# A change to a kernel

A Trainium2 kernel in raw Bass. Each change is traced through the code before it is run; then its result is given, and at the end why.

## The inputs

From the reference program:

~~~python
D_MODEL = 1024
BATCH = 1
SEQ = 512
DEPTH = 1
CHUNK = 64
HEAD_DIM = 64
D_RWKV = 512
D_ATT = 512
D_MIX = D_RWKV + D_ATT
N_RWKV_HEADS = D_RWKV // HEAD_DIM
N_ATT_HEADS = D_ATT // HEAD_DIM
LORA_W = 64
LORA_A = 64
N_LEFT_CHUNKS = 8
BAND = (N_LEFT_CHUNKS + 1) * CHUNK
REL_CLIP = 128
N_REL = CHUNK + REL_CLIP
RMS_EPS = 1e-6
GN_EPS = 64e-5
D_SHIFT = 4 * D_RWKV + LORA_W + LORA_A
D_IN = D_SHIFT + 4 * D_ATT
D_MIX_2 = D_MODEL
SSD_WIDTH = D_MIX_2 // 2
SSD_HEAD_DIM = 64
SSD_HEADS = SSD_WIDTH // SSD_HEAD_DIM
SSD_GROUPS = 2
SSD_STATE = 128
SSD_CONV = 4
SSD_CHUNK = 128
ATTN_WIDTH = D_MIX_2 // 4
ATTN_HEAD_DIM = 64
ATTN_HEADS = ATTN_WIDTH // ATTN_HEAD_DIM
ATTN_BLOCK = 128
CONV_WIDTH = D_MIX_2 - SSD_WIDTH - ATTN_WIDTH
CONV_KERNEL = 31
XBC_WIDTH = SSD_WIDTH + 2 * SSD_GROUPS * SSD_STATE
D_IN_2 = SSD_WIDTH + XBC_WIDTH + SSD_HEADS + 3 * ATTN_WIDTH + ATTN_HEADS + 2 * CONV_WIDTH
N_EXPERT_GROUPS = 4
EXPERTS_PER_GROUP = 8
TOP_K = 2
D_EXPERT = 512
def setup_inputs(seed=0):
    out = dict(first_inputs(seed))
    for name, value in second_inputs(seed + 1).items():
        if name != "x":
            out[name + "_2"] = value
    return out
def setup_inputs(seed=0):
    import zlib
    import numpy as np
    out = dict(_drawn_inputs(seed))
    spreads = {}
    factors = {'b_ada': 3.905,
     'w2': 4.417,
     'k_k': 8.0,
     'k_a': 5.31,
     'lnx_g': 4.336,
     'lnx_b': 8.0,
     'q_norm_g': 8.0,
     'k_norm_g': 8.0,
     'rel_bias': 5.151,
     'norm_mix_g_2': 6.496,
     'ssd_conv_b_2': 7.637,
     'ssd_d_2': 200.0,
     'ssd_norm_g_2': 7.919,
     'fox_f_bias_2': 3.531,
     'fox_norm_g_2': 8.0,
     'cm_conv_b_2': 8.0,
     'cm_ln_g_2': 8.0,
     'cm_ln_b_2': 8.0,
     'norm_ffn_g_2': 5.35,
     'b_router_group_2': 8.0,
     'b_router_expert_2': 8.0,
     'final_norm_g_2': 22.637}
    for name, (base, spread) in spreads.items():
        noise = np.random.default_rng([zlib.crc32(name.encode()), seed]).standard_normal(out[name].shape)
        drawn = base * np.exp(spread * noise) if base else spread * noise
        out[name] = jnp.asarray(drawn.astype(out[name].dtype))
    for name, factor in factors.items():
        out[name] = (out[name] * factor).astype(out[name].dtype)
    return out
~~~

## The kernel

This version passes the check below. Parts that the changes do not touch are left out, as marked.

~~~python
import concourse.bass as bass
from concourse import mybir
from contextlib import ExitStack
P = 128
SEQ, DM = 512, 1024
TT = SEQ // P
KD = DM // P
HD = 64
PAIRS = 4
D_RWKV = 512
N_REL = 192
REL_CLIP, REL_BACK = 128, 63
# ... lines 13 to 60 left out
def build_program(nc, A):
    fp32, i32, u32 = mybir.dt.float32, mybir.dt.int32, mybir.dt.uint32
    ALU, ACT, AX = mybir.AluOpType, mybir.ActivationFunctionType, mybir.AxisListType
    MUL, ADD, SUB, MAX, MIN = ALU.mult, ALU.add, ALU.subtract, ALU.max, ALU.min
    V, S, G, T = nc.vector, nc.scalar, nc.gpsimd, nc.tensor
    ctx = ExitStack()
    with ctx:
# ... lines 68 to 71 left out
        X = sb("X", [P, TT, DM])
        hT = sb("hT", [P, KD, SEQ])
        yT = sb("yT", [P, KD, SEQ])
        cols = sb("cols", [P, NCOLS])
        ident = sb("ident", [P, P])
# ... lines 77 to 84 left out
            def take(self, *shape):
                n = 1
                for d in shape:
                    n *= d
                assert self.at + n <= 36864, (self.at, n)
                a = arena[:, self.at:self.at + n]
                self.at += n
                if len(shape) == 2:
                    a = a.rearrange("p (a b) -> p a b", b=shape[1])
                elif len(shape) == 3:
                    a = a.rearrange("p (a b c) -> p a b c", b=shape[1], c=shape[2])
                return a
# ... lines 97 to 105 left out
        fills, fill_at = [], {}
# ... lines 107 to 115 left out
        def plan(name, by):
            if name in held:
                b = held[name]
                free_banks[0].append(b)
            else:
                b = free_bank()
            bank_of.append(b)
            bank_before.append(last_on[b])
            last_on[b] = len(fills)
            fill_at[name] = len(fills)
            fills.append((name, by))
# ... lines 127 to 133 left out
        for k in range(EARLY):
            plan(("hT", 0, k), "act" if k % 2 else "dve")
        for k in range(EARLY, KD):
            plan(("hT", 0, k), "act" if k % 2 else "dve")
# ... lines 138 to 228 left out
        def plan_hT(i, t):
            plan(("hT", i, t, 0), "dve")
            plan(("hT", i, t, 1), "act")
# ... lines 232 to 239 left out
        for t, half in OUT0:
# ... lines 241 to 272 left out
        for n in range(TT):
            plan(("xtok", n), "dve")
        plan(("z", 0), "act")
        for n in range(2):
            plan(("cb", n), "dve")
        for n in range(2):
            plan(("btok", n), "act")
        plan(("fnorm",), "act")
        plan(("cmean",), "dve")
        for c in range(2):
            plan(("st", c), "dve")
        plan(("z", 1), "act")
        plan(("cvar",), "act")
        plan(("st", 2), "dve")
        for i in range(4):
            if i < 2:
                plan(("z", i + 2), "act")
# ... lines 290 to 295 stand in the diff
        plan(("slots",), "dve")
        plan(("places",), "dve")
        given = {"act": {}, "dve": {}}
        for name, by in fills:
            given[by][name] = len(given[by]) + 1
        filled = sem("psum_filled")
        emptied = {"act": sem("psum_emptied_by_act"), "dve": sem("psum_emptied_by_dve")}
        pe_next, empty_next = [0], {"act": [1], "dve": [1]}
        class Own:
            def __init__(self, eng, name):
                self.eng, self.sem, self.n = eng, sem(name), 0
            def done(self, ins):
                self.n += 1
                ins.then_inc(self.sem, 1)
                self.eng.wait_ge(self.sem, self.n)
        def fill(name, ahead=0):
            n = pe_next[0] + ahead
            assert fills[n][0] == name, (fills[n], name)
            if bank_before[n] is not None:
                old, by = fills[bank_before[n]]
                T.wait_ge(emptied[by], given[by][old])
            return banks[bank_of[n]]
        def begin(name):
            n = fill_at[name]
# ... lines 320 to 323 left out
        def full(ins):
            ins.then_inc(filled, 1)
            pe_next[0] += 1
        def take(eng, name):
            eng.wait_ge(filled, fill_at[name] + 1)
            return banks[bank_of[fill_at[name]]]
        def empty(eng, by, ins, name):
            assert given[by][name] == empty_next[by][0], name
            empty_next[by][0] += 1
            ins.then_inc(emptied[by], 1)
            eng.wait_ge(emptied[by], given[by][name])
        def wait_emptied(eng, name):
            by = fills[fill_at[name]][1]
            eng.wait_ge(emptied[by], given[by][name])
# ... lines 338 to 373 left out
        modc = [modc01[:, 0:KD], modc01[:, KD:2 * KD]] + [tiny(KD) for _ in range(4)]
        AB = [tiny(KD) for _ in range(3)]
        ss, rstd = tiny(TT), tiny(TT)
# ... lines 377 to 390 left out
        s_xn = sem("xn_made")
# ... lines 392 to 452 left out
        xn_tiles = [[arena[:, 28672 + t * DM:28672 + (t + 1) * DM] for t in range(TT)],
# ... lines 454 to 475 left out
        b3 = lambda a, n=P: a.rearrange("p (c t) -> p c t", t=n)
        CH = lambda c: slice(c * P, (c + 1) * P)
        def sp_block1(sp):
            sp.dma_start(cols[:, :], A["cols"]).then_inc(s_cols, 16)
            sp.dma_start(X[:, :, :], A["x"][0].rearrange("(t p) d -> p t d", p=P)).then_inc(s_x, 16)
# ... lines 481 to 497 left out
            for n, name in enumerate(chunk_fill):
                if n >= NRING:
                    sp.wait_ge(filled, fill_at[chunk_fill[n - NRING]] + 1)
# ... lines 501 to 514 left out
        def pool_block1(eng):
# ... lines 516 to 526 left out
            done(G.memset(ident[:, :], 0.0))
# ... lines 528 to 540 left out
            done(G.affine_select(out=ident[:, :], in_=ident[:, :], compare_op=ALU.not_equal, fill=1.0,
# ... lines 542 to 560 left out
            done(G.tensor_copy(ident_half[0:64], ident[0:64, 0:HD]))
            done(G.tensor_copy(ident_half[64:128], ident[64:128, HD:P]))
# ... lines 563 to 572 left out
            def mod_cols(i, at):
                eng.dma_start(modc[i], mod_dram[at:at + DM].rearrange("(p k) -> p k", k=KD)).then_inc(s_modld, 16)
            bias_load(1)
            for p in range(PAIRS):
                eng.wait_ge(s_lt, 2 * p + 2)
                for l in range(1, LEVELS - 1):
                    if l > 2:
                        eng.wait_ge(filled, fill_at[("W", p, l - 2)] + 1)
                    done(G.tensor_tensor(Lfc[l % 2], LTc, level_up[:, l:l + 1, 0:HD].to_broadcast([P, 8, HD]), MUL))
                    eng.sem_inc(s_lf, 1)
                mod_io(1 + p)
                if not p:
# ... lines 585 to 587 left out
                    done(G.tensor_copy(er[0:8, 0:383], er[0:8, 383:384].to_broadcast([8, 383])))
                    done(G.tensor_copy(er[0:8, 575:ERL], er[0:8, 574:575].to_broadcast([8, ERL - 575])))
                    eng.dma_start(er_dram, er[0:8, 0:ERL].unsqueeze(1).to_broadcast([8, COPIES, ERL])).then_inc(s_biasst, 16)
# ... lines 591 to 595 left out
            eng.wait_ge(filled, fill_at[("Y", PAIRS - 1)] + 1)
# ... lines 597 to 603 left out
            eng.wait_ge(s_biasld, 16 * 8)
            done(G.memset(bias[0:64, :, 448:512], -NEG))
            eng.sem_inc(s_const, 1)
        def act_norm(i):
            for t in range(TT):
                last = S.activation(xn[:, t, :], X[:, t, :], ACT.Square, accum_out=ss[:, t:t + 1])
            act.done(last)
            act.done(S.activation(rstd, ss, ACT.Ln, scale=1.0 / DM, bias=eps_rms))
            act.done(S.activation(rstd, rstd, ACT.Exp, scale=-0.5))
            S.sem_inc(s_sq_rows, 1)
        s_sq_rows = sem("row_norms_made")
        NORM0 = 1
        def act_norm_tile(i, t, junk):
            S.wait_ge(s_blk1, TT * (i - 1) + t + 1)
            act.done(S.activation(junk, X[:, t, :], ACT.Square, accum_out=ss[:, t:t + 1]))
            act.done(S.activation(rstd[:, t:t + 1], ss[:, t:t + 1], ACT.Ln, scale=1.0 / DM, bias=eps_rms))
            act.done(S.activation(rstd[:, t:t + 1], rstd[:, t:t + 1], ACT.Exp, scale=-0.5))
# ... lines 621 to 626 stand in the diff
                                    bias=modc[2 * i][:, k:k + 1])
            empty(S, "act", last, ("hT", i, t, 1))
        def act_norm_tiles(i, junk, before_last=None):
# ... lines 630 to 657 stand in the diff
                ins = T.matmul(bank[:, :], yT[:, k, CH(t)], w_outs[i][:, k, 512 * half:512 * half + 512],
                               start=first and not m, stop=last and m == len(ks) - 1)
            if last:
                full(ins)
        def pe_out(i, before_tile, first_tile=None, after_tile=None):
            for t in range(TT):
                before_tile(t)
                if not t and first_tile is not None:
                    first_tile()
                    continue
                for half in range(2):
                    pe_out_part(i, t, half, fill(("out", i, t, half)), range(KD), True, True)
                    if t and not half:
                        pe_hT_tile(i + 1, t - 1)
                if t > 1 and after_tile is not None:
                    after_tile(t - 2)
# ... lines 674 to 678 left out
        def dve_norm(i):
            V.wait_ge(s_sq_rows, i + 1)
            for t in range(TT):
                last = V.tensor_scalar(xn[:, t, :], X[:, t, :], rstd[:, t:t + 1], None, MUL)
            dve.done(last)
            V.sem_inc(s_xn, 1)
        def dve_gain(i, gain):
            dve.done(V.scalar_tensor_tensor(AB[i], modc[2 * i + 1], 1.0,
                                            cols[:, COL_AT[gain]:COL_AT[gain] + KD], ADD, MUL))
        def pe_norm(i, ks):
            T.wait_ge(s_xn, i + 1)
            for k in ks:
                bank = fill(("hT", i, k))
                for t in range(TT):
                    last = T.transpose(bank[:, CH(t)], xn[:, t, k::KD], ident[:, :])
                full(last)
        def dve_hT(i):
            for k in range(0, KD, 2):
                bank = take(V, ("hT", i, k))
                empty(V, "dve", V.tensor_scalar(hT[:, k, :], bank[:, :], AB[i][:, k:k + 1],
                                                modc[2 * i][:, k:k + 1], MUL, ADD), ("hT", i, k))
# ... lines 700 to 710 left out
        def pe_proj(name, rows=P, wait_hT=False):
            bank = fill(name)
            w = chunk_ready(name)
            for k in range(KD):
                if wait_hT:
                    wait_emptied(T, ("hT", 0, k))
                last = T.matmul(bank[0:rows, :], w[:, k, 0:rows], hT[:, k, :], start=k == 0, stop=k == KD - 1)
            full(last)
        def pe_rows(name, src):
            bank = fill(name)
            w = chunk_ready(name)
            for t in range(TT):
                for k in range(KD):
                    last = T.matmul(bank[:, CH(t)], src[:, k, CH(t)], w[:, k, :], start=k == 0, stop=k == KD - 1)
            full(last)
        BK = lambda m: slice(m * HD, (m + 1) * HD)
        def gram_low(p):
            two = []
            for h in range(2):
                two.append(fill(("gram", p, h, 0), h))
            for c in range(TT):
                for q in range(2):
                    for h in range(2):
                        r = slice(64 * h, 64 * h + 64)
                        last = T.matmul(two[h][64 * q:64 * q + 64, BK(c)], alr[p % 2][r, c, 0, BK(q)],
# ... lines 736 to 738 left out
        def gram_up(p, j, i, src):
            two = [fill(("gram", p, h, j), h) for h in range(2)]
            for u in range(2):
                c = 2 * i + u
                for h in range(2):
                    r = slice(64 * h, 64 * h + 64)
                    last = T.matmul(two[h][:, 256 * u:256 * u + 256], src[r, CH(c)],
# ... lines 746 to 755 left out
        def pe_block1(eng):
            eng.wait_ge(s_cact, 1)
            def lora(p):
                for name, r in ((("zw", p), 0), (("za", p), 64)):
                    full(T.matmul(fill(name)[:, :], w2sb[r:r + 64, CH(p)], TW[r:r + 64, :], start=True, stop=True))
# ... lines 761 to 779 left out
            for k in range(KD):
                for h in range(2):
                    last = T.matmul(banks[ADA_BANK][64 * h:64 * h + 64, 2 * k:2 * k + 2], mod_row[:, k::KD], ident[:, 32 * h::64], start=True, stop=True)
# ... lines 783 to 797 left out
            for p in range(PAIRS):
                q = p + 1 if p + 1 < PAIRS else None
                ada_k, va_quarter = [0], [0]
                def va_rows(count):
                    for _ in range(0 if q else count):
# ... lines 803 to 807 left out
                        for k in range(KD):
                            last = T.matmul(bank[:, CH(t)], hT[:, k, CH(t)], w[:, k, :], start=k == 0, stop=k == KD - 1)
# ... lines 810 to 816 left out
                for c in range(TT):
                    bank = fill(("tok", p, c))
                    for i, src in enumerate((alr[p % 2][:, c, 0, :], t_b[:, CH(c)], t_k2[:, CH(c)], sh[:, 2, CH(c)])):
                        last = T.transpose(bank[:, CH(i)], src, ident[:, :])
# ... lines 821 to 883 left out
                for c in range(TT):
                    for h in range(2):
                        last = T.matmul(bank[64 * h:64 * h + 64, CH(c)], tok[:, c, 0, h * HD:(h + 1) * HD],
# ... lines 887 to 890 left out
                def out_chunk(c, bank):
                    for h in range(2):
                        o = bank[64 * h:64 * h + 64, CH(c)]
# ... lines 894 to 899 left out
                for c in range(TT):
# ... lines 901 to 909 left out
                    if c + 1 < TT:
                        bank = fill(("S", p, c))
                        if c:
                            T.matmul(bank[:, 0:P], ident[:, :], Sb[:, c - 1, :], start=True, stop=False)
# ... lines 914 to 933 left out
            def scores(p, t):
# ... lines 935 to 937 left out
                two = [fill(("score", p, t, h), h) for h in range(2)]
                for h in range(2):
                    r = slice(64 * h, 64 * h + 64)
                    full(T.matmul(two[h][:, 0:n], qns[r, p % 2, CH(t)], kns[r, p % 2, 0:n], start=True, stop=True))
            def turn_probs(i, p, t):
                for h in range(2):
                    eng.wait_ge(s_prob, 2 * i + h + 1)
                    bank = fill(("PT", p, t, h))
                    for j in range(t + 1):
                        last = T.transpose(bank[:, CH(j)], sc[:, 2 * (i % 2) + h, CH(j)], ident[:, :])
                    full(last)
            def out_rows(i, p, t):
# ... lines 950 to 952 left out
                for j in range(t + 1):
                    for h in range(2):
                        last = T.matmul(bank[64 * h:64 * h + 64, 0:P], va[:, j, (2 * p + h) * HD:(2 * p + h + 1) * HD],
                                        PTs[:, 2 * (i % 2) + h, CH(j)], start=j == 0, stop=j == t)
                full(last)
            def proj_part(name, bank, ks):
                w = chunk_ready(name)
                for k in ks:
                    last = T.matmul(bank[:, :], w[:, k, :], hT[:, k, :], start=k == 0, stop=k == KD - 1)
# ... lines 962 to 1007 left out
            def values_and_dt(t):
                for half in range(2):
                    wait_emptied(eng, ("hT", 1, t, half))
                bank = fill(("fvd", t))
                for k in range(KD):
                    last = T.matmul(bank[:, 0:FVD], hT[:, k, CH(t)], fv_w[:, k, :], start=k == 0, stop=k == KD - 1)
# ... lines 1014 to 1024 left out
        def act_block1(eng):
# ... lines 1026 to 1032 left out
            def proj_raw(p, n):
# ... lines 1034 to 1036 left out
                empty(S, "act", S.activation(raw[:, item % 2, 1:513], bank[:, :], ACT.Copy), ("proj", p, PROJ_ORDER[n]))
            def va_out(n):
                bank = take(S, ("va", n))
                empty(S, "act", S.activation(va[:, :, CH(n)], b3(bank[:, :]), ACT.Copy), ("va", n))
            eng.wait_ge(s_first_in, 1)
            for k in range(1, KD, 2):
                bank = take(S, ("hT", 0, k))
                empty(S, "act", S.activation(hT[:, k, :], bank[:, :], ACT.Identity, scale=AB[0][:, k:k + 1],
                                             bias=modc[0][:, k:k + 1]), ("hT", 0, k))
            bank = take(S, ("wa",))
            empty(S, "act", S.activation(raw[:, 0, 1:513], bank[:, :], ACT.Copy), ("wa",))
# ... lines 1048 to 1091 left out
            for p in range(PAIRS):
                q = p + 1 if p + 1 < PAIRS else None
                for c in range(TT):
                    bank = take(S, ("tok", p, c))
                    empty(S, "act", S.activation(tok[:, c, :, :], b3(bank[:, :]), ACT.Copy), ("tok", p, c))
# ... lines 1097 to 1100 left out
                for i in range(2):
                    for h in range(2):
                        two = b3(take(S, ("gram", p, h, 1 + i))[:, :], 256)
                        m = 4 * h + 2 * i
                        last = S.activation(LTc[r, m:m + 2, :], two[r, :, r], ACT.Copy)
# ... lines 1106 to 1109 left out
                for l in range(1, LEVELS):
                    r = slice(0 if l < LEVELS - 1 else 64, 128)
                    bank = take(S, ("W", p, l))
                    empty(S, "act", S.activation(Wc[r], b3(bank[r, :], HD), ACT.Copy), ("W", p, l))
# ... lines 1114 to 1132 left out
                empty(S, "act", S.activation(akv.rearrange("p c h i -> p (c h i)"), bank[:, :], ACT.Copy), ("akv", p))
# ... lines 1134 to 1136 left out
                empty(S, "act", S.activation(TaT.rearrange("p c t -> p (c t)"), bank[:, :], ACT.Copy), ("TaT", p))
                for c in range(TT):
                    bank = take(S, ("U", p, c))
                    empty(S, "act", S.activation(Ut[:, c, :], bank[:, 0:P], ACT.Copy), ("U", p, c))
# ... lines 1141 to 1145 left out
                empty(S, "act", S.activation(t_y, bank[:, :], ACT.Copy), ("Y", p))
# ... lines 1147 to 1149 left out
            def aproj_out(p, j):
# ... lines 1151 to 1156 left out
                if j < 2:
                    S.activation(aq[:, j, :], bank[:, :], ACT.Copy)
                    empty(S, "act", S.activation(asq[:, j, :], bank[:, :], ACT.Square), name)
                    eng.sem_inc(s_asq, 1)
                else:
                    S.activation(aq[:, j, :], bank[:, :], ACT.Copy)
# ... lines 1163 to 1181 left out
            empty(S, "act", S.activation(aq[:, 0, :], bank[:, :], ACT.Copy), ("aproj", 0, 0))
# ... lines 1183 to 1191 left out
            for i, (p, t) in enumerate(STEPS_A):
# ... lines 1193 to 1199 left out
                for h in range(2):
# ... lines 1201 to 1203 left out
                    empty(S, "act", S.activation(PTs[:, 2 * (i % 2) + h, 0:n], bank[:, 0:n], ACT.Copy), name)
# ... lines 1205 to 1246 left out
        def dve_block1(eng):
# ... lines 1248 to 1255 left out
            dve.done(V.tensor_copy(cactB[:, :, :], cact.rearrange("p (k m) -> p k m", m=1).to_broadcast([P, 2 * KD, 32])))
# ... lines 1257 to 1281 left out
            def decays(p):
                dve_sigmoid(("decay", p))
                dve.done(V.tensor_tensor_scan(t_cum, scan_mask, t_ld, 0.0, MUL, SUB))
                cum3 = b3(t_cum)
                dve.done(V.tensor_copy(midf, cum3[:, :, 63]))
                dve.done(V.tensor_tensor(cum3, cum3, midf.rearrange("p (c o) -> p c o", o=1).to_broadcast([P, TT, P]), SUB))
# ... lines 1288 to 1295 left out
            def operands(p):
# ... lines 1297 to 1301 left out
                V.scalar_tensor_tensor(a[:, :, 0, :], b3(t_kk), -1.0, b3(t_exc), MUL, MUL)
                V.tensor_tensor(a[:, :, 1, :], b3(r_), b3(t_cum), MUL)
# ... lines 1304 to 1340 left out
            eye8 = ident_half.rearrange("p (o t) -> p o t", o=1).to_broadcast([P, 8, HD])
            tri2 = tri.rearrange("p (o a) t -> p o (a t)", o=1).to_broadcast([P, 2, 2 * P])
            def gram_masked(p, j, dst, i):
                for h in range(2):
                    bank = take(V, ("gram", p, h, j))
                    m = 4 * h + 2 * i
                    empty(V, "dve", V.tensor_tensor(dst[:, m:m + 2, :, :].rearrange("p m a t -> p m (a t)"),
                                                    b3(bank[:, :], 256), tri2, MUL), ("gram", p, h, j))
            def level_add(p, l):
                for n, dst in (("D", Dc), ("DT", Tc)):
                    bank = take(V, (n, p, l))
                    empty(V, "dve", V.tensor_tensor(dst, b3(bank[:, :], HD), dst, ADD), (n, p, l))
            for p in range(PAIRS):
                q = p + 1 if p + 1 < PAIRS else None
                for h in range(2):
                    bank = take(V, ("gram", p, h, 0))
                    empty(V, "dve", V.tensor_tensor(Dc[:, 4 * h:4 * h + 4, :], b3(bank[:, 0:256], HD),
                                                    level_lo[:, 0:HD].rearrange("p (o t) -> p o t", o=1).to_broadcast([P, TT, HD]), MUL),
# ... lines 1359 to 1364 left out
                for i in range(2):
                    for h in range(2):
                        two = b3(take(V, ("gram", p, h, 1 + i))[:, :], 256)
                        m = 4 * h + 2 * i
                        last = V.tensor_copy(LTc[r, m:m + 2, :], two[r, :, r])
# ... lines 1370 to 1372 left out
                dve.done(V.tensor_tensor(Tc, LTc, level_up[:, 0:1, 0:HD].to_broadcast([P, 8, HD]), MUL))
# ... lines 1374 to 1403 left out
                empty(V, "dve", V.tensor_tensor(Dc[0:64], b3(bank[0:64, :], HD), Dc[0:64], ADD), ("D", p, l))
                bank = take(V, ("DT", p, l))
                V.tensor_tensor(DmT[0:64, :, 0:HD], b3(bank[0:64, :], HD), Tc[0:64], ADD)
                empty(V, "dve", V.tensor_tensor(DmT[64:128, :, HD:P], b3(bank[64:128, :], HD), Tc[64:128], ADD), ("DT", p, l))
# ... lines 1408 to 1410 left out
                empty(V, "dve", V.tensor_copy(DmT[0:64, :, HD:P], b3(bank[0:64, :], HD)), ("DT", p, LEVELS - 1))
# ... lines 1412 to 1453 left out
            def out_rows(p, t):
                name = ("O", p, t)
                bank = take(V, name)
                empty(V, "dve", V.tensor_tensor(yT[:, 4 + p, CH(t)], bank[:, 0:P], aegs[:, p % 2, CH(t)], MUL), name)
# ... lines 1458 to 1488 left out
            for t, half in OUT0:
                dve_out_half(0, t, half, gateB, asq[:, 0, :])
                if half == 1 and t == 1 or half == 0:
                    dve_hT_tile(1, t - 1)
                if half:
                    dve_xn_tile(1, t)
            dve_hT_tile(1, TT - 1)
        def dve_out_half(i, t, half, gate, tmp):
            name = ("out", i, t, half)
            cs = slice(512 * half, 512 * half + 512)
            bank = take(V, name)
            empty(V, "dve", V.tensor_tensor(tmp, bank[:, :], gate[:, cs], MUL), name)
            dve.done(V.tensor_tensor(X[:, t, cs], X[:, t, cs], tmp, ADD))
            if half:
                V.sem_inc(s_blk1, 1)
        def dve_out(i, gate, tmp):
            for t in range(TT):
                for half in range(2):
# ... lines 1507 to 1514 stand in the diff
        MASKED = 2.0 ** 100
        LATE_TAP = 30 - 2 * 2 * TT
        ac_dram = nc.dram_tensor("sums_scratch", [12, SEQ], fp32, kind="Internal").ap()
        mask12 = side[0:12, 1536:2048]
        wr = side[:, 1536:1536 + KD * 36].rearrange("p (k n) -> p k n", n=36)
        wrb = side[:, 1536 + KD * 36:1536 + KD * 36 + 36]
        last_row = side[:, 2048:2176]
        m1 = Arena()
        un = m1.take(2, 542)
        cv = m1.take(2, SEQ)
        fq = m1.take(2, SEQ)
        fk = m1.take(2, SEQ)
        fv = m1.take(TT, 256)
        cumk = m1.take(4, SEQ)
        fsc = m1.take(4, SEQ)
        fo = m1.take(2, SEQ)
# ... lines 1531 to 1562 left out
        s_blk1 = sem("block1_done")
# ... lines 1564 to 1578 left out
        s_gate2 = sem("gate2_loaded")
        def pool_block2(eng):
# ... lines 1581 to 1589 left out
            done(G.tensor_copy(ident16, ident[:, :]))
# ... lines 1591 to 1598 left out
            eng.wait_ge(s_blk1, TT)
# ... lines 1600 to 1610 left out
            eng.dma_start(wr, A["w_router"].rearrange("(p k) n -> p k n", k=KD)).then_inc(s_gate2, 16)
            eng.dma_start(wrb, bass.AP(A["b_router"].tensor, 0, [[0, P], [1, 36]])).then_inc(s_gate2, 16)
            eng.wait_ge(s_m1free, 1)
            eng.dma_start(gate2, bass.AP(mod_dram.tensor, 5 * DM, [[0, P], [1, DM]])).then_inc(s_gate2, 16)
            for t in range(TT):
                eng.wait_ge(s_xn, NORM0 + TT + t + 1)
                eng.dma_start(xn_dram[CH(t), :], xn_tiles[1][t]).then_inc(s_xnst, 16)
                eng.wait_ge(s_xnst, 16 * (t + 1))
            eng.wait_ge(filled, fill_at[("hT", 2, TT - 1, 1)] + 1)
# ... lines 1620 to 1627 left out
        def act_block2(eng):
            def copy_out(name, dst, src=None, **kw):
                bank = take(S, name)
                empty(S, "act", S.activation(dst, bank[:, :] if src is None else src(bank), kw.pop("func", ACT.Copy), **kw), name)
            def values_and_dt(t):
                bank = take(S, ("fvd", t))
                S.activation(fv[:, t, :], bank[:, 0:256], ACT.Copy)
                empty(S, "act", S.activation(dt_rows[:, t, :], bank[:, 256:FVD], ACT.Copy), ("fvd", t))
# ... lines 1636 to 1638 left out
            act_norm_tiles(1, lambda t: xn_tiles[0][t], first_values)
# ... lines 1640 to 1663 left out
            def z_out(i):
                bank = take(S, ("z", i))
                S.activation(zz[:, i, :], bank[:, :], ACT.Copy)
# ... lines 1667 to 1688 left out
            def out_rows(i):
                g, t = STEPS_F[i]
                copy_out(("fO", i), fo[:, g, CH(t)], lambda bank: bank[:, 0:P])
            def decay_exp(h):
                d, sums = ssd_tiles(h)
                for c in range(TT):
                    last = S.activation(d[:, CH(c)], sums[:, CH(c)], ACT.Relu, scale=-1.0, bias=tk[:, c, 1, h:h + 1])
# ... lines 1696 to 1779 left out
        def pe_block2(eng):
            for i in range(2):
                pe_proj(("glu_a", i))
                if not i:
                    wait_emptied(eng, ("fvd", TT - 1))
                    bank = fill(("dtf",))
                    for t in range(TT):
                        last = T.matmul(bank[0:12, CH(t)], dt_rows[:, t, :], ident[:, :], start=True, stop=True)
# ... lines 1788 to 1794 left out
            for c in range(TT):
                for a, src in ((0, L12), (1, AC12)):
                    last = T.transpose(bank[:, (2 * c + a) * 12:(2 * c + a + 1) * 12], src[:, CH(c)], ident[0:12, 0:12])
# ... lines 1798 to 1800 left out
            def scores(i):
                g, t = STEPS_F[i]
                n = (t + 1) * P
                two = [fill(("fs", i, h), h) for h in range(2)]
                for h in range(2):
                    r = slice(64 * h, 64 * h + 64)
                    T.matmul(two[h][:, 0:n], fq[r, g, CH(t)], fk[r, g, 0:n], start=True, stop=False)
                for h in range(2):
                    full(T.matmul(two[h][:, CH(t)], ident16, causal16, start=False, stop=True))
            def turn_probs(i):
                t = STEPS_F[i][1]
                for h in range(2):
                    eng.wait_ge(s_fprob, 2 * i + h + 1)
                    bank = fill(("fPT", i, h))
                    for j in range(t + 1):
                        last = T.transpose(bank[:, CH(j)], fsc[:, 2 * (i % 2) + h, CH(j)], ident[:, :])
                    full(last)
            def out_rows(i):
# ... lines 1819 to 1822 left out
                for j in range(t + 1):
                    for h in range(2):
                        last = T.matmul(bank[64 * h:64 * h + 64, 0:P], fv[:, j, (2 * g + h) * HD:(2 * g + h + 1) * HD],
                                        fpt[:, 2 * (i % 2) + h, CH(j)], start=j == 0, stop=j == t)
# ... lines 1827 to 1837 left out
            for n in range(TT):
                bank = fill(("xtok", n))
                for i in range(4):
                    last = T.transpose(bank[:, CH(i)], xc[:, i, CH(n)], ident[:, :])
# ... lines 1842 to 1844 left out
            for n in range(2):
                bank = fill(("cb", n))
                for c in range(TT):
                    last = T.matmul(bank[:, CH(c)], xc[:, 4 + n, CH(c)], xc[:, 6 + n, CH(c)], start=True, stop=True)
                full(last)
            for n in range(2):
                bank = fill(("btok", n))
                for u in range(2):
                    for g in range(2):
                        last = T.transpose(bank[:, CH(2 * u + g)], xc[:, 4 + g, CH(2 * n + u)], ident[:, :])
# ... lines 1855 to 1870 left out
            def ssd_rows(i):
# ... lines 1872 to 1874 left out
                for c in range(TT):
                    for u in range(2):
                        hh = 2 * i + u
                        d, cm = ssd_tiles(hh)
                        o = bank[64 * u:64 * u + 64, CH(c)]
                        last = T.matmul(o, xdt[:, c, hh * HD:(hh + 1) * HD], d[:, CH(c)], start=True, stop=c == 0)
                        if c:
                            last = T.matmul(o, prev[:, c - 1, hh * HD:(hh + 1) * HD], cm[:, CH(c)], start=False, stop=True)
                full(last)
            wait_emptied(eng, ("btok", 1))
            chunk_state(0)
            chunk_state(1)
            pe_proj(("z", 1))
            eng.wait_ge(s_cact2, C_SQUARED)
            both(("cvar",), (fsc[:, 0, :], fsc[:, 1, :]))
            chunk_state(2)
            for i in range(4):
                if i < 2:
                    pe_proj(("z", i + 2))
                ssd_rows(i)
            lg_bank = banks[bank_of[fill_at[("logits",)]]]
            old, by = fills[bank_before[fill_at[("logits",)]]]
            def logits(t):
# ... lines 1898 to 1910 stand in the diff
                both(("snorm", 0), (bsq[:, 0, :], bsq[:, 1, :]))
# ... lines 1912 to 1917 stand in the diff
                eng.wait_ge(s_y2, 2)
                for half in range(2):
                    pe_out_part(1, 0, half, two[half], (2, 3), False, True)
            eng.wait_ge(s_wo, 128)
            pe_out(1, lambda t: None, first_tile, logits)
            eng.wait_ge(s_chosen, 1)
            bank = fill(("rank",))
            T.matmul(bank[:, 0:TT * NE], tri[:, 0, :], chosen.rearrange("p t n -> p (t n)"), start=True, stop=False)
            for j in range(1, TT):
                T.matmul(bank[:, j * NE:TT * NE], ones, chosen[:, 0:TT - j, :].rearrange("p t n -> p (t n)"),
                         start=False, stop=j == TT - 1)
            eng.wait_ge(s_chosen, 2)
            full(T.matmul(bank[:, TT * NE:5 * NE], ones, r_sum, start=True, stop=True))
            eng.wait_ge(s_hot, 1)
            bank = fill(("slots",))
            for n in range(2 * TT):
                last = T.matmul(bank[0:MT, 0:NE + NOV], hot_pos[:, n, :], hot_tile[:, n, :], start=n == 0, stop=n == 2 * TT - 1)
# ... lines 1935 to 1942 left out
        def dve_block2(eng):
# ... lines 1944 to 1993 left out
            empty(V, "dve", V.tensor_tensor(dte, b3(bank[:, 0:48], 12), tk[:, :, 1, :], SUB), ("alast",))
            eng.sem_inc(s_al, 1)
            per_head = lambda a: a.rearrange("p (h o) -> p h o", o=1).to_broadcast([P, 8, HD])
            def cb_out(n):
                bank = take(V, ("cb", n))
                empty(V, "dve", V.tensor_tensor(b3(cbT[:, n, :]), b3(bank[:, :]), tri[:, 1:2, :].to_broadcast([P, TT, P]), MUL), ("cb", n))
            def x_out(n):
                bank = take(V, ("xtok", n))
                empty(V, "dve", V.tensor_tensor(b3(xdt[:, n, :], HD), b3(bank[:, :], HD), per_head(tk[:, n, 0, 0:8]), MUL), ("xtok", n))
            def xdt_decayed(c):
                if c >= 2:
                    eng.wait_ge(filled, fill_at[("st", c - 2)] + 1)
                dve.done(V.tensor_tensor(b3(xde[:, c % 2, :], HD), b3(xdt[:, c, :], HD), per_head(dte[:, c, 0:8]), MUL))
# ... lines 2007 to 2035 left out
            def probs(i):
                n = (STEPS_F[i][1] + 1) * P
                two = slice(2 * (i % 2), 2 * (i % 2) + 2)
                eng.wait_ge(s_fexp, 2 * i + 2)
                dve.done(V.reciprocal(frec[:, two], fsum[:, two]))
# ... lines 2041 to 2095 left out
            dve_sigmoid(("cnv",))
            for i in range(2):
                last = V.scalar_tensor_tensor(yT[:, 6 + i, :], cv[:, i, :], col("cm_ln_b_2", i), un[:, i, 0:SEQ], ADD, MUL)
            dve.done(last)
            eng.sem_inc(s_m1free, 1)
            ssd_gated(0)
            for i in (1, 2):
                z_clamp(i)
                ssd_operands(2 * i + 2)
                ssd_operands(2 * i + 3)
            z_clamp(3)
            for i in range(1, 4):
                ssd_gated(i)
            for g in range(2):
                eng.wait_ge(s_srn, g + 1)
                for i in (2 * g, 2 * g + 1):
                    dve.done(V.scalar_tensor_tensor(yT[:, i, :], zz[:, i, :], col("ssd_norm_g_2", i), e0[:, g, :], MUL, MUL))
# ... lines 2113 to 2118 stand in the diff
            dve_final(eng)
        def x_clamp(eng, i):
            eng.wait_ge(s_xexp, i + 1)
            dve_clamp(("xbc", i), e0[:, i % 2, :])
        def x_silu(eng, i):
            dve_sigmoid(("xbc", i))
            dve.done(V.tensor_tensor(xc[:, i, :], e0[:, i % 2, :], xc[:, i, :], MUL))
            eng.sem_inc(s_xc, 1)
        def state(c):
            bank = take(V, ("st", c))
            if not c:
                empty(V, "dve", V.tensor_copy(prev[:, 0, :], bank[:, :]), ("st", 0))
                return
            dve.done(V.tensor_tensor(b3(prev[:, c, :], HD), b3(prev[:, c - 1, :], HD),
                                     al[:, c, 0:8].rearrange("p (h o) -> p h o", o=1).to_broadcast([P, 8, HD]), MUL))
            empty(V, "dve", V.tensor_tensor(prev[:, c, :], bank[:, :], prev[:, c, :], ADD), ("st", c))
        iotas = sb("iotas", [P, 68])
# ... lines 2136 to 2147 left out
        r_lg = rt(TT, 36)
# ... lines 2149 to 2155 left out
        r_half = hT[:, 2, 0:TT * MT].rearrange("p (n m) -> p n m", m=MT)
        r_place = hT[:, 3, 0:NE + NOV]
        KT = 2 * TT
        hot_pos = hT[:, 0, :].rearrange("p (n m) -> p n m", m=MT)
        hot_tile = hT[:, 1, 0:8 * (NE + NOV)].rearrange("p (n m) -> p n m", m=NE + NOV)
# ... lines 2161 to 2173 left out
        ov_first = sb("ov_first", [1, NE + 1], i32)
        last_hot = hT[:, 4, 0:TT * MT].rearrange("p (t m) -> p t m", m=MT)
        s_rt_in, s_rt_exp, s_routed = sem("router_ready_for_exp"), sem("router_exp_made"), sem("routed")
        s_xnst = sem("xn_stored")
        xn_dram = nc.dram_tensor("xn_scratch", [SEQ, DM], fp32, kind="Internal").ap()
        def bc(a, n):
            return a.rearrange("p (t o) -> p t o", o=1).to_broadcast([P, TT, n])
        def bt(a, n):
            return a.rearrange("p (o n) -> p o n", o=1).to_broadcast([P, TT, n])
        def dve_router(eng):
            done = dve.done
            def first_max(oh, vals, m, n, mi):
                done(V.reduce_max(m, vals, AX.X))
                done(V.tensor_tensor(oh, vals, bc(m, n), ALU.is_equal))
                c = r_cand[:, :, 0:n]
                done(V.scalar_tensor_tensor(c, oh, -1024.0, bt(iota[:, 0:n], n), MUL, ADD))
# ... lines 2190 to 2196 stand in the diff
            eng.sem_inc(s_rt_in, 1)
            by_group = lambda a: a.rearrange("p t (g e) -> p t g e", e=8)
            hot_g = r_ohg.rearrange("p t (g o) -> p t g o", o=1).to_broadcast([P, TT, 4, 8])
            picked = by_group(r_t[:, 0:TT, :])
            done(V.tensor_tensor(picked, by_group(r_lg[:, :, 4:36]), hot_g, MUL))
            done(V.reduce_sum(r_el, r_t[:, 0:TT, :].rearrange("p t (g e) -> p t e g", e=8), AX.X))
            first_max(r_oh1, r_el, r_m1, 8, r_mi1)
            done(V.scalar_tensor_tensor(r_el2, r_oh1, NEG, r_el, MUL, ADD))
            first_max(r_oh2, r_el2, r_m, 8, r_mi2)
            done(V.tensor_tensor(r_d, r_m, r_m1, SUB))
            eng.sem_inc(s_rt_in, 1)
            for k, oh in enumerate((r_oh1, r_oh2)):
                last = V.tensor_tensor(by_group(r_oh[:, TT * k:TT * k + TT, :]),
                                       oh.rearrange("p t (o e) -> p t o e", o=1).to_broadcast([P, TT, 4, 8]), hot_g, MUL)
            done(last)
            done(V.tensor_tensor(chosen, r_oh[:, 0:TT, :], r_oh[:, TT:KT, :], ADD))
            eng.sem_inc(s_chosen, 1)
            done(V.reduce_sum(r_sum, chosen.rearrange("p t n -> p n t"), AX.X))
# ... lines 2215 to 2219 left out
            done(V.reduce_sum(r_pg, r_eg, AX.X))
# ... lines 2221 to 2224 left out
            per_row = lambda a, n: a.rearrange("p (r o) -> p r o", o=1).to_broadcast([P, a.shape[1], n])
            to_rows = lambda a, m, n: a.rearrange("p (o n) -> p o n", o=1).to_broadcast([P, m, n])
# ... lines 2227 to 2229 left out
            done(V.reduce_sum(r_rk, r_t, AX.X))
            empty(V, "dve", V.tensor_tensor(r_over, per_row(bank[:, 4 * NE:5 * NE], STEPS), to_rows(thr, NE, STEPS), ALU.is_gt), ("rank",))
            done(V.reduce_sum(r_nov, r_over, AX.X))
# ... lines 2233 to 2235 left out
            done(V.reduce_sum(r_xk, r_t, AX.X))
            done(V.tensor_tensor(r_qs, per_row(r_rk, STEPS), to_rows(thr, KT, STEPS), ALU.is_ge))
            done(V.reduce_sum(r_q, r_qs, AX.X))
# ... lines 2239 to 2246 left out
            done(V.tensor_tensor(hot_pos.rearrange("p (k t) m -> p k t m", k=2), hot_pos.rearrange("p (k t) m -> p k t m", k=2),
                                 tok1.rearrange("p (a t b) -> p a t b", a=1, b=1).to_broadcast([P, 2, TT, MT]), MUL))
# ... lines 2249 to 2276 left out
        hflat = hT[:, :, :].rearrange("p k t -> p (k t)")
# ... lines 2278 to 2284 left out
        class Steps:
            def __init__(self, which):
                (self.xT, self.gate_up, self.exp, self.hid, self.turned, self.hidT, self.down, self.rows,
# ... lines 2288 to 2331 left out
        def sp_experts(eng):
# ... lines 2333 to 2380 left out
            for t in range(TT):
                eng.wait_ge(s_rows, t + 1)
                eng.dma_start(A["out"][CH(t), :], yg[:, 2 * t, :]).then_inc(s_out, 16)
            eng.wait_ge(s_out, 16 * TT)
        def pool_experts(eng):
# ... lines 2386 to 2397 left out
            def scatter(tile, steps, i, e, picked, n):
                eng.wait_ge(steps.rows, n + 1)
# ... lines 2400 to 2449 left out
        def pe_experts(eng):
# ... lines 2451 to 2457 left out
            def turn_rows(tile, steps, n, turn, bank=0):
# ... lines 2459 to 2461 left out
                for k in range(KD):
                    last = T.transpose(banks[bank][:, MT * k:MT * k + MT], tile.xg[:, k::KD], ident[0:MT, 0:MT])
# ... lines 2464 to 2473 left out
            def turn_hidden(tile, steps, n):
                eng.wait_ge(steps.hid, n + 1)
                for j in range(2):
                    last = T.transpose(banks[4][:, CH(j)], tile.hid[:, CH(j)], ident[:, :])
# ... lines 2478 to 2523 left out
            def add_x(t, stop):
                for half in range(2):
                    ins = T.matmul(sum_banks[t][half][:, :], ident[:, :], X[:, t, 512 * half:512 * half + 512],
# ... lines 2527 to 2533 left out
            def sums():
# ... lines 2535 to 2537 left out
                eng.wait_ge(first.rows, NE)
# ... lines 2539 to 2552 left out
            for t in range(TT):
                for q in range(2):
                    turned = T.matmul(banks[6][MT * q:MT * q + MT, CH(t)], last_hot[:, t, :], ident[:, :], start=True, stop=True)
# ... lines 2556 to 2562 left out
        def act_experts(eng):
# ... lines 2564 to 2570 left out
            def hidden_out(tile, steps, n):
                eng.wait_ge(steps.turned, n + 1)
                S.activation(tile.hidT.rearrange("p j h m -> p (j h m)"), banks[4][:, 0:256], ACT.Copy).then_inc(steps.hidT, 1)
            def body(it, u, e):
# ... lines 2575 to 2578 left out
                if isinstance(e, int) and e == NE - 1:
                    eng.wait_ge(s_spread, 2)
                    for half in range(2):
                        last = S.activation(finalG[:, 512 * half:512 * half + 512], banks[4 * half][:, :], ACT.Copy)
# ... lines 2583 to 2589 left out
            for half, at in enumerate((yflat, hflat)):
                last = S.activation(at[:, 3840:4096], banks[6][:, 256 * half:256 * half + 256], ACT.Copy)
# ... lines 2592 to 2594 left out
        def dve_experts(eng):
            A2, B2 = (a.rearrange("p (k o) -> p k o", o=1).to_broadcast([P, KD, MT]) for a in (AB[2], modc[4]))
            for steps in (first, more_):
                eng.sem_inc(steps.xT, 1)
            def rows_in(tile, steps, n, turn, bank=0):
                eng.wait_ge(tile.xf, turn + 2)
                V.tensor_tensor(tile.xT, b3(banks[bank][:, :], MT), A2, MUL).then_inc(steps.xT_own, 1)
# ... lines 2602 to 2612 left out
            def rows_gated(tile, steps, u, n, turn):
# ... lines 2614 to 2618 left out
                V.tensor_tensor(tile.yo, banks[5 + u][:, :], gate_rows, MUL).then_inc(steps.rows, 1)
            def body(it, u, e):
# ... lines 2621 to 2625 left out
                if last:
                    rows_gated(tiles[u0], first, u0, e - 1, it0)
                    for k in range(2):
                        dve.done(V.tensor_scalar(diag[:, k, :], ident[:, :], wts[:, k, TT - 1:TT], None, MUL))
# ... lines 2630 to 2650 left out
        def act_final(eng):
            for t in range(TT):
# ... lines 2653 to 2658 left out
                act.done(S.activation(rstd[:, t:t + 1], ss_half[1][:, t:t + 1], ACT.Ln, scale=1.0 / DM, bias=ss[:, t:t + 1]))
                act.done(S.activation(rstd[:, t:t + 1], rstd[:, t:t + 1], ACT.Exp, scale=-0.5))
                eng.sem_inc(s_r3, 1)
        def dve_final(eng):
            eng.wait_ge(s_copied, 2)
            for t in range(TT):
                eng.wait_ge(s_r3, t + 1)
                for half in range(2):
                    c = slice(512 * half, 512 * half + 512)
                    last = V.scalar_tensor_tensor(yg[:, 2 * t, c], sum_banks[t][half][:, :], rstd[:, t:t + 1], finalG[:, c], MUL, MUL)
                dve.done(last)
                eng.sem_inc(s_rows, 1)
        def add_rows(eng, t):
            eng.wait_ge(s_fin[t], 16)
            for k in range(2):
                dve.done(V.scalar_tensor_tensor(X[:, t, :], yg[:, 2 * t + k, :], wts[:, k, t:t + 1], X[:, t, :], MUL, ADD))
# ... lines 2675 to 2732 left out
~~~

## The check

Each version is built for the chip and then run in the instruction-level simulator with its race detector on. The run must end, and the outputs must be finite and agree with the reference within bounds. A version can fail by a data race, a semaphore race, a deadlock, NaN or inf, wrong values, a read of memory that it has not written, or a refusal by the build. The simulator fills memory that was never written with NaN and refuses most reads of bytes that still belong to an earlier tile. The race detector takes semaphore waits and drains, with what follows from them, as order. Queue order serves between TensorE's matmuls and transposes, except in the row-tile case below; on another engine it does not order a compute instruction's write after an earlier compute instruction's read, whatever the distance. It also counts as data races, when nothing orders them, two engines on one PSUM bank and 32-partition quadrant, reads included; two matmuls from different row tiles of one tiling mode into one bank and quadrant; and two Pool instructions in which different Q7 cores both read or both write the same 16 partitions, the cores being counted from each operand's start partition. A wait on an engine's compute instruction covers its earlier compute instructions. Most reads of SBUF or PSUM bytes last written under another tensor's name are refused, padding included.

## Change 1, to the kernel above

~~~diff
--- before.py
+++ after.py
@@ -290,6 +290,7 @@
             plan(("ys", i), "dve")
         for g in range(2):
             plan(("snorm", g), "act")
+        plan(("rconst",), "dve")
         plan_out(1)
         plan(("logits",), "dve")
         plan(("rank",), "dve")
@@ -621,6 +622,9 @@
             S.sem_inc(s_sq_rows, 1)
         def act_hT_tile(i, t):
             bank = take(S, ("hT", i, t, 1))
+            if i == 2:
+                empty(S, "act", S.activation(hT[:, 4:8, CH(t)], b3(bank[:, :]), ACT.Copy), ("hT", i, t, 1))
+                return
             for j in range(4):
                 k = 4 + j
                 last = S.activation(hT[:, k, CH(t)], bank[:, CH(j)], ACT.Identity, scale=AB[i][:, k:k + 1],
@@ -630,28 +634,38 @@
             for t in range(TT):
                 if t:
                     act_hT_tile(i, t - 1)
+                if i == 2 and t == TT - 1:
+                    act_hT_tile(i, t)
                 act_norm_tile(i, t, junk(t))
             if before_last is not None:
                 before_last()
-            act_hT_tile(i, TT - 1)
+            if i == 1:
+                act_hT_tile(i, TT - 1)
         def dve_xn_tile(i, t):
             V.wait_ge(s_sq_rows, NORM0 + TT * (i - 1) + t + 1)
             if i == 2 and t >= 2:
-                V.wait_ge(filled, fill_at[("hT", 2, t - 2, 1)] + 1)
                 V.wait_ge(s_xnst, 16 * (t - 1))
             dve.done(V.tensor_scalar(xn_tiles[i - 1][t], X[:, t, :], rstd[:, t:t + 1], None, MUL))
             V.sem_inc(s_xn, 1)
         def dve_hT_tile(i, t):
             bank = take(V, ("hT", i, t, 0))
+            if i == 2:
+                empty(V, "dve", V.tensor_copy(hT[:, 0:4, CH(t)], b3(bank[:, :])), ("hT", i, t, 0))
+                return
             for k in range(4):
                 last = V.tensor_scalar(hT[:, k, CH(t)], bank[:, CH(k)], AB[i][:, k:k + 1], modc[2 * i][:, k:k + 1], MUL, ADD)
             empty(V, "dve", last, ("hT", i, t, 0))
         def pe_hT_tile(i, t):
-            T.wait_ge(s_xn, NORM0 + TT * (i - 1) + t + 1)
+            if i == 1:
+                T.wait_ge(s_xn, NORM0 + t + 1)
+                rows = xn_tiles[0][t]
+            else:
+                T.wait_ge(s_blk1, TT + t + 1)
+                rows = X[:, t, :]
             for half in range(2):
                 bank = fill(("hT", i, t, half))
                 for j in range(4):
-                    last = T.transpose(bank[:, CH(j)], xn_tiles[i - 1][t][:, 4 * half + j::KD], ident[:, :])
+                    last = T.transpose(bank[:, CH(j)], rows[:, 4 * half + j::KD], ident[:, :])
                 full(last)
         def pe_out_part(i, t, half, bank, ks, first, last):
             for m, k in enumerate(ks):
@@ -1507,8 +1521,9 @@
                     dve_out_half(i, t, half, gate, tmp)
                     if t and not half:
                         dve_hT_tile(i + 1, t - 1)
+                if t == TT - 1:
+                    dve_hT_tile(i + 1, t)
                 dve_xn_tile(i + 1, t)
-            dve_hT_tile(i + 1, TT - 1)
         side = sb("side", [P, 2176])
         mask16 = sb("mask16", [P, 2 * P], mybir.dt.bfloat16)
         ident16, causal16 = mask16[:, 0:P], mask16[:, P:2 * P]
@@ -1898,13 +1913,14 @@
                 for half in range(2):
                     wait_emptied(eng, ("hT", 2, t, half))
                 if not t:
+                    wait_emptied(eng, ("rconst",))
                     eng.wait_ge(emptied[by], given[by][old])
                 for k in range(KD):
                     last = T.matmul(lg_bank[:, 36 * t:36 * t + 36], hT[:, k, CH(t)], wr[:, k, :], start=k == 0, stop=k == KD - 1)
                 if t == TT - 1:
                     full(last)
             def first_tile():
-                two = [fill(("out", 1, 0, half), 2 + half) for half in range(2)]
+                two = [fill(("out", 1, 0, half), 3 + half) for half in range(2)]
                 eng.wait_ge(s_m1free, 1)
                 pe_out_part(1, 0, 0, two[0], (4, 5, 6, 7), True, False)
                 eng.wait_ge(s_ysq, 2)
@@ -1912,6 +1928,11 @@
                 pe_out_part(1, 0, 1, two[1], (4, 5, 6, 7), True, False)
                 eng.wait_ge(s_ysq, 4)
                 both(("snorm", 1), (xdt[:, 2, :], xdt[:, 3, :]))
+                eng.wait_ge(s_gate2, 32)
+                bank = fill(("rconst",))
+                for k in range(KD):
+                    last = T.matmul(bank[:, 0:36], modc[4][:, k:k + 1].to_broadcast([P, P]), wr[:, k, :], start=k == 0, stop=k == KD - 1)
+                full(last)
                 eng.wait_ge(s_y2, 1)
                 for half in range(2):
                     pe_out_part(1, 0, half, two[half], (0, 1), False, False)
@@ -2113,6 +2134,9 @@
                 eng.sem_inc(s_y2, 1)
             eng.sem_inc(s_slots, 2)
             eng.wait_ge(s_gate2, 48)
+            bank = take(V, ("rconst",))
+            V.tensor_tensor(wr, wr, AB[2].rearrange("p (k o) -> p k o", o=1).to_broadcast([P, KD, 36]), MUL)
+            empty(V, "dve", V.tensor_tensor(wrb, bank[:, 0:36], wrb, ADD), ("rconst",))
             dve_out(1, gate2, out_tmp)
             dve_router(eng)
             dve_experts(eng)
@@ -2190,7 +2214,8 @@
                 done(V.tensor_reduce(mi, c, AX.X, MIN))
                 done(V.tensor_tensor(oh, c, bc(mi, n), ALU.is_equal))
             bank = take(V, ("logits",))
-            empty(V, "dve", V.tensor_tensor(r_lg, b3(bank[:, 0:144], 36), bt(wrb, 36), ADD), ("logits",))
+            empty(V, "dve", V.tensor_tensor(r_lg, b3(bank[:, 0:144], 36), bc(rstd, 36), MUL), ("logits",))
+            done(V.tensor_tensor(r_lg, r_lg, bt(wrb, 36), ADD))
             lg_g = r_lg[:, :, 0:4]
             first_max(r_ohg, lg_g, r_m, 4, r_mig)
             done(V.tensor_tensor(r_eg, lg_g, bc(r_m, 4), SUB))
~~~

### Trace

1. The diff, hunk by hunk.
 - Plan: a new DVE-emptied PSUM fill `("rconst",)` goes between `("snorm", 1)` and `plan_out(1)`.
 - `act_hT_tile`: for i == 2, a plain copy of the bank into `hT[:, 4:8, CH(t)]`.
 - `act_norm_tiles`: for i == 2, tile 3 is evacuated before its norm.
 - `dve_xn_tile`: the wait on `filled` for `("hT", 2, t-2, 1)` goes.
 - `dve_hT_tile`: a plain copy into `hT[:, 0:4, CH(t)]`.
 - `pe_hT_tile`: for i == 2 it transposes `X[:, t, :]` after `s_blk1 >= TT+t+1`.
 - `dve_out`: the last hT tile moves ahead of the last xn tile.
 - `logits`: waits for rconst to be emptied. `first_tile`: ahead 2 becomes 3, `s_gate2 >= 32`, and eight matmuls from `modc[4]` and `wr`.
 - `dve_block2`: scales `wr` by `AB[2]` and adds the constant to `wrb`.
 - Router: logits are multiplied by `rstd`, then `wrb` is added.

2. Fill numbering. Let snorm 0 be fill n. Then snorm 1 is n+1, rconst n+2, out(1,0,0) n+3 and out(1,0,1) n+4. At entry to `first_tile`, pe_next is n, so the early fill of half 0 is n+3 and of half 1 n+4, matching `3 + half`. The fulls run snorm 0, snorm 1, rconst, out halves. The assert in `fill` holds. DVE empties rconst before out(1,0,0), as planned, so `given` agrees with `empty_next`.

3. Algebra. The old logit was sum over (p,k) of (X·rstd·A + B)·w, plus b. The new one is rstd·sum(X·A·w) + sum(B·w) + b. The broadcast stationary operand [P,P] gives each output row the sum of `modc[4][p,k]*wr[p,k,n]`, the second term. `X[:, 4*half+j::KD]` puts column 8p+k on partition p, as `wr` does through "(p k) n". The bank writes 36 columns, start at k = 0 and stop at k = 7. `bc(rstd, 36)` gives [P,4,36]. The values are right if the operands have landed.

4. Does PE transpose a finished X tile? `dve_out_half(1, t, 1)` increments `s_blk1` after `dve.done` of the second half. Block 1 gave 4, so t = 0 needs 5, t = 1 needs 6 and t = 3 needs 8. Each is that tile's own increment on DVE. The order holds.

5. Does the removed `filled` wait guard anything now? It protected an xn slot against PE's reading of tile t-2. PE now reads X for i == 2, and Pool's store of the slot is covered by `s_xnst >= 16*(t-1)`: 16 at t = 2, 32 at t = 3, with Pool waiting after each store. Only one xn store is in flight. This closes.

6. Deadlock at the last tile? DVE does out(1,3,0), hT(2,2,0), out(1,3,1), hT(2,3,0), then xn 3. ACT does hT(2,2,1), hT(2,3,1), then norm 3, whose `s_blk1` wait is met by then. PE's transposes of tile 3 need only `s_blk1 = 8`. For t = 0, DVE passes both `s_y2` increments before it takes rconst, and PE fills rconst before waiting on `s_y2`. There is no cycle. The lines after `after_tile(t - 2)` are left out.

7. Is `wr` changed under a reader? DVE takes rconst, which waits for its full increment, so the matmuls have read `wr`. PE's logits wait for rconst emptied, whose increment on DVE follows the scaling of `wr`. The scaling and the `wrb` add touch different columns: 1536 to 1823 against 1824 to 1859. `rstd` reaches the router through the `s_sq_rows` wait of the last xn tile. These hold.

8. Who orders PE's read of `modc[4]`? It is loaded by a Pool DMA in block 1 on `s_modld`. The DVE wait belonging to `dve_gain(2)` is in lines left out, so this access is not settled here.

9. Who orders PE's first read of `wr`? The sole new line is `eng.wait_ge(s_gate2, 32)`. Pool's lines on that semaphore stand together without a gap: `eng.dma_start(wr, ...).then_inc(s_gate2, 16)`, `eng.dma_start(wrb, ...).then_inc(s_gate2, 16)`, `eng.wait_ge(s_m1free, 1)`, `eng.dma_start(gate2, ...).then_inc(s_gate2, 16)`. Three DMAs carry 16 each, 48 in all. Can the third be in flight before the first two have landed? Pool waits only on `s_m1free` between them. DVE raises that after the conv `yT` rows, and no printed line ties it to the landing of `wr` or `wrb`.

10. PE itself passed `eng.wait_ge(s_m1free, 1)` earlier in `first_tile`, so when it stands at 32 the gate2 DMA may already be issued. Value 32 can then come from wr + wrb, from wrb + gate2, from wr + gate2, or from partial counts of all three. Does queue order close it? The Trainium skill's DMA page says that DMAs on one engine or queue are not ordered in completion, that transfers sharing a semaphore can fill one another's counts, and that an intermediate value does not show which bytes landed. It does not close.

11. Did the earlier version have this exposure? Its printed wait is DVE's `eng.wait_ge(s_gate2, 48)`, the full total, which only all three can meet. PE read `wr` in `logits` after hT tiles that DVE emptied following that wait. The new 32 is the first printed partial wait with the third increment unordered. A data race on `wr` would be the consequence of the same fault, since PE can read it with its DMA outstanding.

12. Weighing. Bank numbering, values, tile order and the rewrite of `wr` hold up as printed. The `modc[4]` order is unseen and does not carry the verdict. The one fault is the wait at 32, which different increments can meet. It depends on no particular timing, because nothing orders the gate2 increment after the wait or the earlier two before it. The detector is expected to report a semaphore race on `s_gate2` at this wait, ahead of any data consequence.

Verdict before the run: it fails with a semaphore race (chance of passing: 10 in 100).

### Result

The version failed with a semaphore race.

~~~text
SemaphoreRace: PE (I-7236) waits for semaphore $189 gate2_loaded >= 32, which can be met by Pool (I-793) (incremented it to 16), Pool (I-794) (incremented it to 32) and also by Pool (I-794) (incremented it to 32), Pool (I-796) (incremented it to 48): on hardware the wait may pass after either.
~~~

## Trying a fix

Steps 9 and 10 found it: PE (I-7236) waits for gate2_loaded at 32, while Pool's I-793, I-794 and I-796 each add 16, the last unordered against that wait. The repair waits for the full 48, as `dve_block2` does; PE has already passed `s_m1free`.

~~~diff
--- before.py
+++ after.py
@@ -1929,5 +1929,5 @@
                 eng.wait_ge(s_ysq, 4)
                 both(("snorm", 1), (xdt[:, 2, :], xdt[:, 3, :]))
-                eng.wait_ge(s_gate2, 32)
+                eng.wait_ge(s_gate2, 48)
                 bank = fill(("rconst",))
                 for k in range(KD):
~~~

Only all three DMAs together reach 48, so no uncounted increment remains, and `wr` has landed before PE reads it. The third DMA needs `s_m1free`, which PE has passed, so no cycle is visible. Remaining risks are the order of `modc[4]`, the shifted bank plan and ACT's junk tile, all resting on left-out lines and possibly hidden by the first message. They lower the odds without naming a fault. Chance of passing: 74 in 100.

The patched version passed the check.

The run confirms that a wait for the full total removes the semaphore race and that no deadlock follows; the patched version was not run on a chip. The patch cures the fault. It gives up the overlap of the `rconst` matmuls with the `gate2` load, which PE does not read. A Pool wait for 32 before that load was another place to mend. The risks that the forecast rested on left-out lines raised no report.

## Why change 1 failed

The rule that decides: where several DMAs share a semaphore, a wait for a count that some of them in flight are to meet is safe from a DMA increment it did not count only if that increment is ordered after the wait, or after the increments it counted. The Trainium skill's DMA page adds that transfers sharing a semaphore can fill one another's counts. Before the change PE read `wr` only in `logits`, behind DVE's wait for the total. A chip could read stale `wr`.

The trace in hindsight. The trace's forecast was right. Steps 9 and 10 decided it and hold, and the message names two of the pairs that step 10 lists. Step 8 left `modc[4]` open because the wait is in omitted lines, and step 6 noted the omitted lines of `pe_out`. The patched version keeps both and passes, which settles them for the simulator only. The data race on `wr` that step 11 names as a consequence goes with the same repair.

To carry over. When a new reader waits on a semaphore shared by several DMAs, list every increment that can be in flight at that wait. A partial count proves nothing about which DMA landed unless the later ones are ordered after the wait or after the earlier landings.
